# A change to a kernel

A Trainium2 kernel in Tile. Each change is traced through the code before it is run; then its result is given, and at the end why.

## The reference

~~~python
import numpy as np
def setup_inputs():
    batch, num_patches, dim = 32, 196, 768
    mask_ratio = 0.75
    num_masked = int(num_patches * mask_ratio)
    return {
        "pred": np.random.randn(batch, num_masked, dim).astype(np.float32),
        "target": np.random.randn(batch, num_masked, dim).astype(np.float32),
        "norm_pix_loss": True,
    }
def reference(pred: np.ndarray, target: np.ndarray, norm_pix_loss: bool) -> np.ndarray:
    if norm_pix_loss:
        mean = target.mean(axis=-1, keepdims=True)
        var = target.var(axis=-1, keepdims=True)
        target = (target - mean) / np.sqrt(var + 1e-6)
    loss = np.mean((pred - target) ** 2, axis=-1)
    return loss.mean(axis=-1).astype(np.float32)
import numpy as _np_drawn
_drawn = setup_inputs
def setup_inputs():
    _np_drawn.random.seed(312450)
    return _drawn()
~~~

## The kernel

This version passes the check below.

~~~python
from contextlib import ExitStack
import concourse.bass as bass
import concourse.tile as tile
from concourse import bass_utils, mybir
from concourse._compat import with_exitstack
F32 = mybir.dt.float32
BF16 = mybir.dt.bfloat16
ALU = mybir.AluOpType
ACTF = mybir.ActivationFunctionType
@with_exitstack
def kernel_body(
    ctx: ExitStack,
    tc: tile.TileContext,
    pred: bass.AP,
    target: bass.AP,
    norm_pix_loss: bool,
    out: bass.AP,
):
    nc = tc.nc
    pin = tc.keep_in_program_order
    B, N, D = pred.shape
    eps = 1e-6
    P = 128
    J = P // B
    KJ = (N + J - 1) // J
    KM = N - (J - 1) * KJ
    assert KJ == KM + 1
    RP = B * (J - 1)
    half = D // 2
    BANK = 512
    REST = KM
    pred_f = pred.rearrange("b n d -> (b n) d")
    targ_f = target.rearrange("b n d -> (b n) d")
    def rows_of(c):
        return RP if c == REST else P
    data = ctx.enter_context(tc.tile_pool(name="data", bufs=1))
    work = ctx.enter_context(tc.tile_pool(name="work", bufs=16))
    diffs = ctx.enter_context(tc.tile_pool(name="diffs", bufs=5))
    small = ctx.enter_context(tc.tile_pool(name="small", bufs=8))
    singles = ctx.enter_context(tc.tile_pool(name="singles", bufs=1))
    psum1 = ctx.enter_context(tc.tile_pool(name="psum1", bufs=1, space=bass.MemoryType.PSUM))
    stream = []
    def piece(kind, c0, c1, d0=0, d1=D, q="sw"):
        stream.append((kind, c0, c1, d0, d1, q))
    piece("t", 0, 4, q="hw")
    piece("t", REST, REST + 1, q="hw")
    piece("t", 4, 8)
    piece("t", 8, 12)
    piece("p", REST, REST + 1)
    piece("t", 12, 16)
    piece("t", 16, 24)
    piece("p", 0, 4)
    piece("t", 24, 32)
    piece("p", 4, 12)
    piece("t", 32, 36)
    for c in range(12, 24, 4):
        piece("p", c, c + 4)
    for c in range(24, 32, 2):
        piece("p", c, c + 2)
    for c in range(32, 35):
        piece("p", c, c + 1)
    piece("p", KM - 1, KM, 0, BANK)
    piece("p", KM - 1, KM, BANK, D)
    groups = [(0, 1), (2, 3), (REST,)] + [tuple(range(c, c + 4)) for c in range(4, KM, 4)]
    units = [((c, c + 1), 0, D, "ACT" if c < 16 else "DVE+ACT") for c in range(0, 24, 2)]
    units.insert(2, ((REST,), 0, D, "ACT"))
    units += [((24,), 0, D, "DVE"), ((25,), 0, D, "DVE+ACT")]
    for u in [(c, c + 1) for c in range(26, KM - 4, 2)] + [(c,) for c in range(KM - 4, KM - 1)]:
        units += [(u, 0, BANK, "ACT"), (u, BANK, D, "DVE")]
    units += [((KM - 1,), 0, BANK, "ACT"), ((KM - 1,), BANK, D, "DVE")]
    ops, by_name = [], {}
    def op(name, engine, dur, needs, fn, rank=0.0, early=0.0):
        by_name[name] = len(ops)
        ops.append((name, engine, dur, needs, fn, rank, early))
    tbuf, pbuf, sbuf, rs = {}, {}, {}, {}
    KIND = {"t": tbuf, "p": pbuf}
    def load(kind, c0, c1, d0, d1, q):
        x = targ_f if kind == "t" else pred_f
        n, w = rows_of(c0), d1 - d0
        til = data.tile([P, (c1 - c0) * w], BF16 if q == "sw" else F32, name=f"{kind}{c0}_{d0}")
        src = bass.AP(tensor=x.tensor, offset=x.offset + c0 * D + d0,
                      ap=[[N * D, B], [KJ * D, J - 1 if c0 == REST else J], [1, (c1 - c0) * w]])
        eng = {"hw": nc.sync, "hw2": nc.scalar, "sw": nc.gpsimd}[q]
        pin(eng.dma_start(out=til[:n], in_=src))
        for c in range(c0, c1):
            KIND[kind].setdefault(c, []).append((d0, d1, til, (c - c0) * w))
    land, lanes, clock = {}, {"hw": [], "hw2": [], "sw": []}, 2.3
    for i, (kind, c0, c1, d0, d1, q) in enumerate(stream):
        w = (c1 - c0) * (d1 - d0)
        clock += w * rows_of(c0) / P * 0.915 / D + (0.0 if w >= 4 * D else 0.04)
        lanes[q].append(clock + 1.1)
        for c in range(c0, c1):
            land[kind, c, d0] = clock + 1.1
        k = len(lanes[q])
        op(("load", i), {"hw": "SP", "hw2": "ACT", "sw": "POOL"}[q], 0.6, [], lambda a=stream[i]: load(*a), rank=-1.0,
           early=0.0 if k <= 8 else lanes[q][k - 9] + 0.3)
    def landed(kind, c):
        return max(t for (k, cc, d), t in land.items() if k == kind and cc == c)
    ident = singles.tile([P, P], BF16)
    nident = singles.tile([P, P], BF16)
    mask = singles.tile([P, B], F32)
    mask_rest = singles.tile([P, B], F32)
    eps_t = singles.tile([P, 1], F32)
    def identities():
        for til, v in ((ident, 1.0), (nident, -1.0)):
            pin(nc.gpsimd.memset(til, 0.0))
            pin(nc.gpsimd.affine_select(out=til, in_=til, compare_op=ALU.not_equal, fill=v,
                                        base=0, pattern=[[-1, P]], channel_multiplier=1))
    def masks():
        for m, per, n in ((mask, J, P), (mask_rest, J - 1, RP)):
            pin(nc.gpsimd.memset(m, 1.0 / (N * D)))
            pin(nc.gpsimd.affine_select(out=m[:n], in_=m[:n], compare_op=ALU.is_ge, fill=0.0,
                                        base=0, pattern=[[-per, B]], channel_multiplier=1))
            pin(nc.gpsimd.affine_select(out=m[:n], in_=m[:n], compare_op=ALU.is_ge, fill=0.0,
                                        base=per - 1, pattern=[[per, B]], channel_multiplier=-1))
    op("eps", "DVE", 0.1, [], lambda: pin(nc.vector.memset(eps_t, eps)))
    op("ident", "POOL", 1.3, [], identities, rank=-2.0)
    op("masks", "POOL", 1.3, [], masks, rank=-2.0)
    mvs = {}
    def bn(out, parts):
        n = parts[0].shape[0]
        st = small.tile([P, len(parts), 6], F32, name="st")
        for j, x in enumerate(parts):
            pin(nc.vector.bn_stats(out=st[:n, j, :], in_=x))
        pin(nc.vector.bn_aggr(out=out, in_=st[:n, :len(parts)]))
    def stats(g, i):
        n, K = rows_of(g[0]), len(g)
        if i == 0:
            mvs[g] = small.tile([P, K, 2], F32, name="mv")
        if not norm_pix_loss:
            return
        (_, _, til, o), = tbuf[g[i]]
        bn(mvs[g][:n, i], [til[:n, o + a:o + a + half] for a in (0, half)])
    def root(g):
        n, K = rows_of(g[0]), len(g)
        r = small.tile([P, K], F32, name="r")
        nm = small.tile([P, K], F32, name="nm")
        for i, c in enumerate(g):
            rs[c] = (r[:n, i:i + 1], nm[:n, i:i + 1])
        rs[g] = r
        if not norm_pix_loss:
            pin(nc.vector.memset(r, 1.0))
            pin(nc.vector.memset(nm, 0.0))
            return
        mv = mvs[g]
        pin(nc.scalar.activation(out=r[:n], in_=mv[:n, :, 1], func=ACTF.Sqrt, bias=eps_t[:n], scale=1.0))
        pin(nc.scalar.activation(out=nm[:n], in_=mv[:n, :, 0], func=ACTF.Copy, scale=-1.0))
    def recip(g):
        n = rows_of(g[0])
        if norm_pix_loss:
            pin(nc.vector.reciprocal(out=rs[g][:n], in_=rs[g][:n]))
    for k, g in enumerate(groups):
        for i, c in enumerate(g):
            op(("bn", c), "DVE", 1.26, [], lambda g=g, i=i: stats(g, i), rank=k - 50.0 if c < 36 or c == REST else -1.5, early=landed("t", c))
        op(("root", k), "ACT", 0.55, [("bn", c) for c in g], lambda g=g: root(g), rank=-1.0)
        op(("recip", k), "DVE", 0.2, [("root", k)], lambda g=g: recip(g), rank=-60.0)
    group_of = {c: k for k, g in enumerate(groups) for c in g}
    def normalise(u, c):
        n = rows_of(c)
        if c == u[0]:
            s = work.tile([P, 2 * D], BF16, name="s")
            for m, cc in enumerate(u):
                sbuf[cc] = (s, m * D)
        s, so = sbuf[c]
        (_, _, til, o), = tbuf[c]
        r, nm = rs[c]
        pin(nc.gpsimd.tensor_scalar(out=s[:n, so:so + D], in0=til[:n, o:o + D], scalar1=nm, scalar2=r,
                                    op0=ALU.add, op1=ALU.mult))
    zs = {}
    def pred_of(c, d0):
        x0, _, til, o = next(e for e in pbuf[c] if e[0] <= d0 < e[1])
        return til, o + d0 - x0
    def product(u, d0, w, src, so, eye, first):
        n, z = rows_of(u[0]), zs[u, d0]
        runs = [(0, so, w)] if w % D == 0 else [(k * BANK, so + k * D, w // len(u)) for k in range(len(u))]
        for zo, o, e in runs:
            for a in range(0, e, BANK):
                b = min(e, a + BANK)
                pin(nc.tensor.matmul(z[:n, zo + a:zo + b], eye[:n, :n], src[:n, o + a:o + b],
                                     start=first, stop=not first))
    def wide(u):
        return len(u) == 2 or u[0] == KM - 1
    def sub_target(u, d0, w):
        if u in pairs_pe:
            zs[u, d0] = pools["pairs"].tile([P, 3 * BANK], F32, name="z")
            pairs_pe.remove(u)
        else:
            if "parts" not in pools:
                pools["stack"].close()
                pools["parts"] = ctx.enter_context(tc.tile_pool(name="parts", bufs=2, space=bass.MemoryType.PSUM))
                pools["last"] = ctx.enter_context(tc.tile_pool(name="last", bufs=3, space=bass.MemoryType.PSUM))
            if wide(u):
                zs[u, d0] = pools["parts"].tile([P, 2 * BANK], F32, name="zp")
            else:
                zs[u, d0] = pools["last"].tile([P, BANK], F32, name="zl")
        s, so = sbuf[u[0]]
        product(u, d0, w, s, so + d0, nident, True)
    def add_pred(u, d0, w):
        product(u, d0, w, *pred_of(u[0], d0), ident, False)
    def square_act(u, d0, w, dest):
        n, z = rows_of(u[0]), zs[u, d0]
        pin(nc.scalar.activation(out=z[:n, :w], in_=z[:n, :w], func=ACTF.Square, accum_out=dest[:n]))
    def difference(u, d0, w):
        z = zs[u, d0] = diffs.tile([P, 2 * D], BF16, name="zd")
        s, so = sbuf[u[0]]
        til, o = pred_of(u[0], d0)
        K, e = len(u), w // len(u)
        if e == D:
            x, y, v = z[:, :w], til[:, o:o + w], s[:, so:so + w]
        elif K == 1:
            x, y, v = z[:, :w], til[:, o:o + w], s[:, so + d0:so + d0 + w]
        else:
            x = z[:, :w].rearrange("p (k d) -> p k d", d=e)
            y = til[:, o - d0:o - d0 + K * D].rearrange("p (k d) -> p k d", d=D)[:, :, d0:d0 + e]
            v = s[:, so:so + K * D].rearrange("p (k d) -> p k d", d=D)[:, :, d0:d0 + e]
        pin(nc.vector.tensor_tensor(out=x, in0=y, in1=v, op=ALU.subtract))
    def square_dve(u, d0, w, dest):
        z = zs[u, d0][:, :w]
        pin(nc.vector.scalar_tensor_tensor(out=z, in0=z, scalar=1.0, in1=z, op0=ALU.mult, op1=ALU.mult,
                                           accum_out=dest))
    tail = 6
    n_early = len(units) - 1 - tail
    rl = singles.tile([P, n_early], F32)
    rl_sum = singles.tile([P, 1], F32)
    pairs_pe = [u for u, d0, d1, eng in units if eng == "ACT" and (u[0] == REST or len(u) * (d1 - d0) > 2 * BANK)]
    n_pairs = len(pairs_pe)
    pools = {"stack": ExitStack()}
    pools["pairs"] = pools["stack"].enter_context(tc.tile_pool(name="psum", bufs=2, space=bass.MemoryType.PSUM))
    finals = []
    early_ops, users, dusers, dprev, pusers, lusers, seen = [], [], [], [], [], [], set()
    for k, (u, d0, d1, eng) in enumerate(units):
        w = len(u) * (d1 - d0)
        arrive = max(t for (kk, c, d), t in land.items() if kk == "p" and c in u and d < d1)
        norms = [("norm", c) for c in u]
        for c in u:
            if c not in seen:
                op(("norm", c), "POOL", 1.02, [("recip", group_of[c])], lambda u=u, c=c: normalise(u, c), rank=k)
                seen.add(c)
        if k < len(units) - tail:
            if u[0] == REST:
                dest = singles.tile([P, 1], F32, name="rl_rest")
                finals.append((("sq", k), dest, mask_rest, RP))
            else:
                dest = rl[:, len(early_ops):len(early_ops) + 1]
                early_ops.append(("sq", k))
        else:
            dest = singles.tile([P, 1], F32, name=f"rl{k}")
            finals.append((("sq", k), dest, mask, P))
        if eng in ("DVE", "DVE+ACT"):
            op(("diff", k), "DVE", 0.57 * w / D + 0.05, norms + dusers[-5:-4] + dprev[-1:], lambda u=u, d0=d0, w=w: difference(u, d0, w), rank=-2.0,
               early=arrive)
            dusers.append(("sq", k))
            dprev.append(("diff", k))
            if eng == "DVE":
                op(("sq", k), "DVE", 1.0 * w / D, [("diff", k)],
                   lambda u=u, d0=d0, w=w, dest=dest: square_dve(u, d0, w, dest), rank=-1.0)
            else:
                op(("sq", k), "ACT", 0.65 * w / D + 0.22, [("diff", k)],
                   lambda u=u, d0=d0, w=w, dest=dest: square_act(u, d0, w, dest), rank=k)
            continue
        op(("subt", k), "PE", 0.37 * w / D, norms + (users[-2:-1] if len(users) < n_pairs else users[n_pairs - 1:n_pairs] + (pusers[-2:-1] if wide(u) else lusers[-3:-2])) + ["ident"],
           lambda u=u, d0=d0, w=w: sub_target(u, d0, w), rank=k + 0.0)
        op(("pred", k), "PE", 0.37 * w / D, [("subt", k)], lambda u=u, d0=d0, w=w: add_pred(u, d0, w), rank=k,
           early=arrive)
        op(("sq", k), "ACT", 0.65 * w / D + 0.22, [("pred", k)],
           lambda u=u, d0=d0, w=w, dest=dest: square_act(u, d0, w, dest), rank=k)
        users.append(("sq", k))
        if len(users) > n_pairs:
            (pusers if wide(u) else lusers).append(("sq", k))
    acc = psum1.tile([1, B], F32)
    op("rl_sum", "DVE", 0.2, early_ops, lambda: pin(nc.vector.tensor_reduce(
        out=rl_sum, in_=rl, axis=mybir.AxisListType.X, op=ALU.add)), rank=3.0)
    finals.insert(0, ("rl_sum", rl_sum, mask, P))
    turn = []
    def final(vec, m, n):
        turn.append(n)
        pin(nc.tensor.matmul(acc, vec[:n], m[:n], start=len(turn) == 1, stop=len(turn) == len(finals)))
    for i, (need, vec, m, n) in enumerate(finals):
        op(("final", i), "PE", 0.2, [need, "masks"], lambda v=vec, m=m, n=n: final(v, m, n), rank=90.0,
           early=max(land.values()) + 0.4)
    HOP = 0.15
    free = {e: 0.0 for e in ("SP", "POOL", "DVE", "ACT", "PE")}
    free["ACT"] = 0.0
    end, left, order = {}, list(range(len(ops))), []
    while left:
        best = None
        for i in left:
            name, engine, dur, needs, fn, rank, early = ops[i]
            if any(x not in end for x in needs):
                continue
            t = max([free[engine], early] + [end[x] + (0.0 if ops[by_name[x]][1] == engine else HOP) for x in needs])
            key = (t - (1.0 if name[0] == "root" else 0.0), rank, i)
            if best is None or key < best[0]:
                best = (key, i, t)
        _, i, t = best
        name, engine, dur, needs, fn, rank, early = ops[i]
        free[engine] = end[name] = t + dur
        left.remove(i)
        order.append((t, name, engine))
        fn()
    ob = singles.tile([1, B], F32)
    pin(nc.vector.tensor_copy(out=ob, in_=acc))
    nc.sync.dma_start(out=out, in_=ob[0, :])
_INS = ['pred', 'target', 'norm_pix_loss']
_OUTS = [((32,), 'float32')]
_NUMBERS = {'norm_pix_loss': True}
def kernel(**inputs):
    import numpy as _np
    import concourse.bacc as _bacc
    import concourse.tile as _tile
    from concourse import mybir as _mybir
    from concourse.bass_utils import run_bass_kernel_spmd as _run
    nc = _bacc.Bacc("TRN2", target_bir_lowering=False, num_devices=1)
    arrays, args = {}, []
    for name in _INS:
        if name in _NUMBERS:
            args.append(_NUMBERS[name])
            continue
        a = _np.ascontiguousarray(inputs[name])
        if a.dtype.kind in "iu":
            a = a.astype(_np.int64)
        arrays[f"in_{name}_dram"] = a
        args.append(nc.dram_tensor(f"in_{name}_dram", a.shape, _mybir.dt.from_np(a.dtype), kind="ExternalInput").ap())
    for i, (shape, dtype) in enumerate(_OUTS):
        dt = _mybir.dt.from_np(_np.dtype(dtype))
        args.append(nc.dram_tensor(f"out_{i}_dram", shape, dt, kind="ExternalOutput").ap())
    with _tile.TileContext(nc) as tc:
        kernel_body(tc, *args)
    r = _run(nc, [arrays], core_ids=[0])
    got = tuple(r.results[0][f"out_{i}_dram"] for i in range(len(_OUTS)))
    return got[0]
~~~

## The check

Each version is built for the chip and then run in the instruction-level simulator with its race detector on. The run must end, and the outputs must be finite and agree with the reference within bounds. A version can fail by a data race, a semaphore race, a deadlock, NaN or inf, wrong values, a read of memory that it has not written, or a refusal by the build. The simulator fills memory that was never written with NaN and refuses most reads of bytes that still belong to an earlier tile. Tile gives a tile its slot at its first write; tiles of one tag take their slots in the order in which the code first writes them, while other ready work may be reordered; a deadlock over slots is found when the kernel is built.

## Change 1, to the kernel above

~~~diff
--- before.py
+++ after.py
@@ -66,7 +66,8 @@
     units.insert(2, ((REST,), 0, D, "ACT"))
     units += [((24,), 0, D, "DVE"), ((25,), 0, D, "DVE+ACT")]
     for u in [(c, c + 1) for c in range(26, KM - 4, 2)] + [(c,) for c in range(KM - 4, KM - 1)]:
-        units += [(u, 0, BANK, "ACT"), (u, BANK, D, "DVE")]
+        m = half if u[0] == KM - 2 else BANK
+        units += [(v, 0, m, "ACT") for v in ([u] if u[0] < KM - 6 else [(c,) for c in u])] + [(u, m, D, "DVE")]
     units += [((KM - 1,), 0, BANK, "ACT"), ((KM - 1,), BANK, D, "DVE")]
     ops, by_name = [], {}
     def op(name, engine, dur, needs, fn, rank=0.0, early=0.0):
~~~

### Trace

1. The single hunk changes the unit list in the loop over `u`. It adds `m` (`half` = 384 for chunk `KM - 2`, else `BANK` = 512). It splits the ACT unit of any `u` with `u[0] >= KM - 6` into single chunks. It touches the PSUM pools `parts` (tag `zp`) and `last` (tag `zl`), `zs` keys, `rl`, `finals`, `diffs`, and the `pusers`/`lusers` needs.

2. Constants: B=32, N=147, J=4, KJ=37, KM=147-111=36, REST=36. The loop covers `range(26, 32, 2)`, giving (26,27), (28,29), (30,31), then (32,), (33,), (34,). `KM - 6` = 30 and `KM - 2` = 34.
- (26,27) and (28,29): unchanged.
- (30,31): ACT (30,) 0:512, ACT (31,) 0:512, DVE (30,31) 512:768.
- (32,) and (33,): unchanged.
- (34,): ACT 0:384, DVE 384:768.

Every column of each chunk is covered exactly once.

3. Counts: 13+2 units, then 2+2+3+2+2+2, then 2, for 30 against 29 before. `n_early = 30-1-6` = 23. Units k=0..23 are early and one of them is REST, so 23 columns of `rl` are written. The tail k=24..29 is the units of (33,), (34,), (35,), as before. `finals` holds rl_sum, REST and six tail vectors. The counts agree.

4. Who allocates `s` for chunks 30 and 31? `normalise` is registered under `if c not in seen` with the first unit that holds `c`. Before, that was u=(30,31), and `if c == u[0]` made one tile with `sbuf[30]=(s,0)` and `sbuf[31]=(s,768)`. Now norm 30 is bound to u=(30,) and norm 31 to u=(31,). Both satisfy `c == u[0]`, so each runs `s = work.tile([P, 2 * D], BF16, name="s")`. The result is `sbuf[30]=(sA,0)` and `sbuf[31]=(sB,0)`. The write `out=s[:n, so:so + D]` fills columns 0:768 of each tile. Columns 768:1536 of sA have no writer.

5. ACT units (30,) and (31,): `product(u, 0, 512, s, 0, ...)` has 512 % 768 ≠ 0, so runs = [(0,0,512)], reading sA[:,0:512] or sB[:,0:512], both written. `pred_of(31, 0)` gives the tile of piece (30,32) with offset 768 and reads 768:1280, which was loaded. The output is one bank of `zl`. Both units are sound.

6. DVE unit (30,31), 512:768: w=512, K=2, e=256, so the third branch of `difference` runs. `s, so = sbuf[u[0]]` gives (sA,0). Then `v = s[:, so:so + K * D].rearrange(...)[:, :, 512:768]` reads sA columns 512:768 and 1280:1536. Does anything write sA[:,1280:1536]? Chunk 31's normalised data is in sB[:,512:768], and no other line writes an `s` tile. The need `("norm", 31)` orders the op but places nothing in sA. The `tensor_tensor` therefore reads unwritten bytes of sA on every schedule.

7. Are those bytes fresh or an earlier tile's? Count the `s` tiles: 12 pairs for chunks 0..23, REST, (24,), (25,), (26,27), (28,29) make 17. The pool `work` has `bufs=16`. The norm ops share one engine, are ranked by k, and their groups' `recip` ops follow in group order. sA is thus about the 18th tile, and the total rises from 22 to 23. At most a couple of slots would be fresh by then, so sA very probably takes a released slot. The earliest released tiles are (0,1), (2,3), REST and (4,5). In a pair's slot, columns 768:1536 still belong to the earlier tile, and the simulator refuses that read. In REST's slot the upper half was never written, which gives NaN or a refusal. The exact slot depends on the allocator, whose lines are not printed.

8. Chunk 34 at 384: the matmul writes `z[:, 0:384]` and reads s 0:384. The K==1 branch reads `til[:, 384:768]` of piece (34,35) and `s[:, 384:768]`, all written. The key `zs[(34,), 384]` is used consistently by `difference` and `square_dve`.

9. Slots: `parts` now serves (26,27), (28,29), (35,). `last` serves 30, 31, 32, 33, 34 with 3 buffers. `lusers[-3:-2]` puts the subtraction of 33 after the square of 30, and that of 34 after the square of 31. Those squares are emitted earlier, so no cycle forms. PSUM stays at 4+3+1 banks. The extra `s` tile waits on a slot whose readers need only earlier loads and earlier squares, so no slot deadlock appears.

10. Weighing: the build should succeed. The one certain fault is the read of sA[:,1280:1536] in step 6. With 16 slots already cycled, the bytes most likely belong to an earlier tile, so the run is expected to stop on a refused read. NaN reaching the output is the second possibility.

Verdict before the run: it reads memory that it has not written, or goes out of bounds (chance of passing: 2 in 100).

### Result

The version read memory that it had not written, or went out of bounds.

~~~text
RuntimeError: Attempt to read data for sbuf tensor s_472 (id: 125) accessed memory that's potentially conflicting with
  - s_173 (line 162, id: 48)
~~~

## Trying a fix

Step 6 found this fault: `s_472` (id 125) is an `s` tile whose upper half nobody wrote, and its slot still holds bytes of `s_173` (id 48, line 162), as step 7 expected. `normalise` must receive the widest unit holding the chunk, so that 30 and 31 share one tile.

~~~diff
--- before.py
+++ after.py
@@ -236,5 +236,6 @@
         for c in u:
             if c not in seen:
-                op(("norm", c), "POOL", 1.02, [("recip", group_of[c])], lambda u=u, c=c: normalise(u, c), rank=k)
+                whole = max((v[0] for v in units if c in v[0]), key=len)
+                op(("norm", c), "POOL", 1.02, [("recip", group_of[c])], lambda u=whole, c=c: normalise(u, c), rank=k)
                 seen.add(c)
         if k < len(units) - tail:
~~~

Chunks 30 and 31 again fill both halves of one `s` tile, the split ACT units read it at offsets 0 and 768, and the total of `s` tiles returns to 22. Norm 31 now relies on norm 30 having set `sbuf[31]`; both need the same `recip` and run on POOL, so the lower rank goes first. The five `zl` tiles on three slots, never reached in the failed run, are the remaining risk, though their needs match the buffers. Chance of passing: 91 in 100.

The patched version passed the check.

The pass confirms the cure: both halves of the tile now have a writer, and the ACT split and the 384 cut stay. It was not run on a chip. The shared tile keeps its slot until every reader of either chunk is done. The forecast's "never reached in the failed run" is not shown by the message, which does not say which `zl` tiles had run. Splitting the DVE unit per chunk would be another place to mend.

## Why change 1 failed

The deciding rule comes from the code: `e == D` and the K=2 branch of `difference` view both chunks through `sbuf[u[0]]`, so a pair unit needs both in one tile. Before the change (30,31) came first as a pair, and `normalise` filled both halves. A chip would be harmed too (not run): 256 columns of chunk 31 would be differenced against stale data.

The trace in hindsight. Step 6 decided it, built on step 4; both hold. Step 7 rested on the unprinted allocator and on an estimated issue order. The message settles that doubt: the bytes belonged to an earlier `s` tile, so the read was refused; which chunk that tile held is not named. Step 9's finding of no slot deadlock agrees with both builds, and the patched version, with 22 `s` tiles in place of 23, ran to the end. The trace named no second fault, and the patched version's run showed none.

To carry over. When a change splits or reorders the units that share a chunk, check which unit first reaches the allocate-once code, and confirm that every multi-chunk reader finds all its chunks written in the one tile that it views.
